# A change to a kernel

A Trainium2 kernel in raw Bass. Each change is traced through the code before it is run; then its result is given, and at the end why.

## The inputs

From the reference program:

~~~python
D_MODEL = 1024
BATCH = 1
SEQ = 256
DEPTH = 1
HEAD_DIM = 128
H_DELTA = D_MODEL // HEAD_DIM
DK_DELTA = HEAD_DIM
DV_DELTA = HEAD_DIM
CONV_WIDTH = 4
CHUNK = 64
H_DIFF = D_MODEL // HEAD_DIM
DH_DIFF = HEAD_DIM // 2
DV_DIFF = HEAD_DIM
Q_BLOCK = 128
N_BUCKETS = 32
MAX_DISTANCE = 128
N_EXPERTS = 32
TOP_K = 4
D_FF = D_MODEL
SWIGLU_LIMIT = 7.0
SWIGLU_ALPHA = 1.702
EXPERT_BLOCK = 256
EPS = 1e-6
W_DELTA_QK = H_DELTA * DK_DELTA
W_DELTA_V = H_DELTA * DV_DELTA
W_DIFF_QK = H_DIFF * 2 * DH_DIFF
W_DIFF_V = H_DIFF * DV_DIFF
CONV_CH = 2 * W_DELTA_QK + W_DELTA_V
IN_SPLITS = (W_DELTA_QK, W_DELTA_QK, W_DELTA_V, W_DELTA_V, H_DELTA, H_DELTA,
             W_DIFF_QK, W_DIFF_QK, W_DIFF_V, D_MODEL, D_MODEL)
D_IN = sum(IN_SPLITS)
kernel_name = 'hybrid_gdn_diffattn_moe_block'
_drawn_inputs = setup_inputs
def setup_inputs(seed: int = 0) -> dict:
    key = jax.random.key(seed)
    ks = jax.random.split(key, 24)
    def nrm(k, shape, scale):
        return scale * jax.random.normal(k, shape, jnp.float32)
    dt = jnp.exp(jax.random.uniform(ks[5], (DEPTH, H_DELTA), jnp.float32, math.log(1e-3), math.log(1e-1)))
    return {
        'x': nrm(ks[0], (BATCH, SEQ, D_MODEL), 1.0),
        'g_mix': 1.0 + nrm(ks[1], (DEPTH, D_MODEL), 0.02),
        'w_in': nrm(ks[2], (DEPTH, D_MODEL, D_IN), D_MODEL ** -0.5),
        'b_gate': nrm(ks[3], (DEPTH, 2, D_MODEL), 0.1),
        'conv_w': nrm(ks[4], (DEPTH, CONV_WIDTH, CONV_CH), CONV_WIDTH ** -0.5),
        'a_log': jnp.log(jax.random.uniform(ks[6], (DEPTH, H_DELTA), jnp.float32, 1.0, 16.0)),
        'dt_bias': dt + jnp.log(-jnp.expm1(-dt)),
        'g_delta_out': 1.0 + nrm(ks[7], (DEPTH, DV_DELTA), 0.02),
        'q_norm': 1.0 + nrm(ks[8], (DEPTH, DH_DIFF), 0.02),
        'k_norm': 1.0 + nrm(ks[9], (DEPTH, DH_DIFF), 0.02),
        'lambda_q1': nrm(ks[10], (DEPTH, DH_DIFF), 0.1),
        'lambda_k1': nrm(ks[11], (DEPTH, DH_DIFF), 0.1),
        'lambda_q2': nrm(ks[12], (DEPTH, DH_DIFF), 0.1),
        'lambda_k2': nrm(ks[13], (DEPTH, DH_DIFF), 0.1),
        'g_subln': 1.0 + nrm(ks[14], (DEPTH, DV_DIFF), 0.02),
        'rel_bias': nrm(ks[15], (N_BUCKETS, H_DIFF), 0.5),
        'w_o': nrm(ks[16], (DEPTH, D_MODEL, D_MODEL), D_MODEL ** -0.5),
        'g_ffn': 1.0 + nrm(ks[17], (DEPTH, D_MODEL), 0.02),
        'w_router': nrm(ks[18], (DEPTH, D_MODEL, N_EXPERTS), D_MODEL ** -0.5),
        'b_router': nrm(ks[19], (DEPTH, N_EXPERTS), 0.01),
        'w_up': nrm(ks[20], (DEPTH, N_EXPERTS, D_MODEL, 2 * D_FF), D_MODEL ** -0.5),
        'b_up': nrm(ks[21], (DEPTH, N_EXPERTS, 2 * D_FF), 0.02),
        'w_down': nrm(ks[22], (DEPTH, N_EXPERTS, D_FF, D_MODEL), D_FF ** -0.5),
        'b_down': nrm(ks[23], (DEPTH, N_EXPERTS, D_MODEL), 0.02),
    }
def setup_inputs(seed=0):
    import zlib
    import numpy as np
    out = dict(_drawn_inputs(seed))
    spreads = {}
    factors = {'lambda_q1': 5.385, 'b_up': 5.65, 'b_down': 6.483, 'g_delta_out': 3.145}
    for name, (base, spread) in spreads.items():
        noise = np.random.default_rng([zlib.crc32(name.encode()), seed]).standard_normal(out[name].shape)
        drawn = base * np.exp(spread * noise) if base else spread * noise
        out[name] = __import__('jax').numpy.asarray(drawn.astype(out[name].dtype))
    for name, factor in factors.items():
        out[name] = (out[name] * factor).astype(out[name].dtype)
    return out
~~~

## The kernel

This version passes the check below. Parts that the changes do not touch are left out, as marked.

~~~python
import math
from contextlib import ExitStack
import concourse.bass as bass
import numpy as np
from concourse import mybir
F32 = mybir.dt.float32
BF16 = mybir.dt.bfloat16
I32 = mybir.dt.int32
U32 = mybir.dt.uint32
ALU = mybir.AluOpType
ACT = mybir.ActivationFunctionType
AX_X = mybir.AxisListType.X
P = 128
EPS = 1e-6
LAM_INIT = 0.8 - 0.6 * math.exp(-0.3 * 0)
LIMIT = 7.0
ALPHA = 1.702
MAX_DISTANCE = 128
TOP_K = 4
SLOTS = 64
FUTURE = -1e30
def bucket_ranges(n_buckets, seq):
    exact = n_buckets // 2
    n = np.arange(seq)
    nf = np.maximum(n, 1).astype(np.float32)
    far = exact + (np.log(nf / exact) / math.log(MAX_DISTANCE / exact) * (n_buckets - exact)).astype(np.int32)
    b = np.where(n < exact, n, np.minimum(far, n_buckets - 1))
    return [(int(n[b == i].min()), int(n[b == i].max())) for i in range(n_buckets)]
def block_kernel(nc, x, g_mix, w_in, b_gate, conv_w, a_log, dt_bias, g_delta_out, q_norm, k_norm,
                 lambda_q1, lambda_k1, lambda_q2, lambda_k2, g_subln, rel_bias, w_o, g_ffn,
                 w_router, b_router, w_up, b_up, w_down, b_down, out):
    _, T, D = x.shape
    NB = T // P
    KC = D // P
    H = D // P
    E = w_router.shape[2]
    F = w_down.shape[2]
    NBUCK = rel_bias.shape[0]
    assert NB == 2 and KC == 8 and F == D and E == 32
    C_Q, C_K, C_V, C_Z, C_BA = 0, D, 2 * D, 3 * D, 4 * D
    C_QD = 4 * D + 2 * H
    C_KD, C_VD, C_GA, C_GB = C_QD + D, C_QD + 2 * D, C_QD + 3 * D, C_QD + 4 * D
    GROUPS = [C_K, C_Q, C_V, C_QD, C_KD, C_VD, C_Z, C_GA, C_GB]
    NPIECE = 2 * len(GROUPS)
    QD, KD, VD, Z, GA, GB = range(6)
    def w_place(n):
        return (8, 9, 6)[n % 3]
    NSLOT = 11
    PERIOD = 12
    TWICE = 5
    EARLY = {14: (0,), 15: (1,), 16: (2,), 17: (3, 4)}
    NEARLY = 5
    SLABS = 6 * E
    def slab_order():
        order = list(range(NSLOT))
        for s in range(NSLOT, SLABS, 6):
            behind = 5 if s < 48 else 3 if s < 66 else 1 if s < 90 else 0
            order += [s]
            order += range(s + 1, min(s + 6, SLABS))
            order.remove(s)
            order.insert(min(order.index(s + 1) + behind, len(order)) if s + 1 < SLABS else len(order), s)
        return order
    def occupant_before(s):
        return s - 6 if s % 6 == TWICE else s - PERIOD
    SLAB_ORDER = slab_order()
    assert sorted(SLAB_ORDER) == list(range(SLABS))
    COPIES = 32
    WARM = 20
    UP_ORDER = [(c, n) for c in range(6) for n in range(2)] + [(c, n) for n in range(2) for c in (6, 7)]
# ... lines 70 to 74 left out
    after = {}
    def put(i, *its):
        after.setdefault(i, []).extend(its)
# ... lines 78 to 104 left out
        put(22 + 2 * h, ("aw", h))
        put(23 + 2 * h, ("a2", h))
        put(24 + 2 * h, ("a3", h))
    for i in after:
        after[i].sort(key=lambda it: {"aw": 0, "a2": 0, "a1": 2}.get(it[0], 1))
    put(46, ("mt", 0), ("mt", 1))
    put(39, ("odn",))
    put(41, ("oan",))
    sched = []
    extra = {2: [("ba",)], 4: [("gc",)], 5: [("gr",)], 8: [("E",)], 12: [("nr", 0)], 19: [("kq", 0, 0)], 20: [("kq", 0, 1)],
             21: [("kq", 1, 0)], 22: [("kq", 1, 1)]}
    for t in range(24):
        sched.append(("tile", t))
        if 4 <= t < 20:
            sched.append(("nsum", t - 4))
        sched += extra.get(t, [])
    for i in range(48):
        sched.append(("pj", i // 2, i % 2))
        sched += after.get(i, [])
    USES_A = {"kq", "kt", "vt", "n2", "y1", "y2", "y3", "yt", "s1", "o0", "ks", "qs", "o1"}
    nA = {it: i for i, it in enumerate([it for it in sched if it[0] in USES_A])}
    nB = {it: i for i, it in enumerate([it for it in sched if it[0] in ("qt", "ktd")])}
    ROOTS = ["x", "k", "qd", "kd", "oa", "od", "r0", "r1"]
    ctx = ExitStack()
    with ctx:
        ctx.enter_context(nc.allow_non_contiguous_dma(reason="small parameter vectors"))
        def sb(name, shape, dt=F32):
            return ctx.enter_context(nc.sbuf_tensor(name, shape, dt))
        def sem(name):
            return ctx.enter_context(nc.semaphore(name))
        ring = sb("ring", [P, NSLOT, 4 * D])
        xt = sb("xt", [P, NB, D])
        hT = ring[:, 10, 0:2 * D].rearrange("p (c t) -> p c t", c=KC)
        buf_c = ring[:, 10, 2 * D:4 * D]
        buf_a = sb("buf_a", [P, 2 * D])
        buf_b = sb("buf_b", [P, 2 * D])
        consts = sb("consts", [P, 5, P])
        plan = sb("plan", [P, 768])
        ident, tri, negm, gdor, gsubr = (consts[:, i, :] for i in range(5))
        bup3 = sb("bup3", [96, 2 * D], BF16)
        wrt = sb("wrt", [P, KC, E])
        brow = sb("brow", [P, E])
        tri_b = sb("tri_b", [P, P], BF16)
        ones_b = sb("ones_b", [P, P], BF16)
        iota_s = sb("iota_s", [P, P])
        iota_e = sb("iota_e", [P, E])
        seleye = sb("seleye", [96, 160], BF16)
        selE = sb("selE", [96, SLOTS], BF16)
        ones = sb("ones", [P, 1])
        par = sb("par", [P, 112])
        wba = sb("wba", [P, KC, 2 * H])
        sm = sb("sm", [P, 600])
        nr_i = sb("nr_i", [1, 2], I32)
        def heads_of(ap):
            return ap.rearrange("p (b h j) -> p b h j", b=NB, h=H)
        kqT = ring[:, 0, :].rearrange("p (h b s j) -> p h b s j", h=H, b=NB, s=2)
        Vp = heads_of(ring[:, 1, 0:2 * D])
        EP = heads_of(ring[:, 1, 2 * D:])
# ... lines 163 to 178 left out
        sqb = ring[:, 4, 2304:3328].rearrange("p (i t) -> p i t", i=4)
        atq = ring[:, 4, 0:2 * D].rearrange("p (h t) -> p h t", h=H)
        atk = ring[:, 4, 2 * D:].rearrange("p (h t) -> p h t", h=H)
        NBU = 2 * D // 4
# ... lines 183 to 190 left out
        aT = [ring[:, 5, 2304 + 384 * i:2304 + 384 * (i + 1)].rearrange("p (k q) -> p k q", k=3) for i in range(2)]
        tmpg = [ring[:, 5, 3 * D + 512 * i:3 * D + 512 * (i + 1)] for i in range(2)]
        junk = ring[:, 7, 2 * D:3 * D]
        gbias = ring[:, 7, 0:2 * D].rearrange("p (g d) -> p g d", g=2)
        xn = buf_a[:, :].rearrange("p (b d) -> p b d", b=NB)
        qdt = xn
        OD = xn
        kdt = buf_b[:, :].rearrange("p (b d) -> p b d", b=NB)
        OA = kdt
        OA_h = heads_of(buf_b[:, :])
        OD_h = heads_of(buf_a[:, :])
        gz = buf_c[:, :].rearrange("p (b d) -> p b d", b=NB)
        gz_h = heads_of(buf_c[:, :])
        sq_c = gz
        mixT = hT
        pb = ctx.enter_context(nc.psum_tensor("pb", [P, 8, 512], F32))
        psA = pb[:, 2:4, :].rearrange("p b (h j) -> p (b h) j", h=4)
        psA2 = pb[:, 2:4, :].rearrange("p b (h s j) -> p (b h) s j", h=2, s=2)
        psA_f = pb[:, 2:4, :].rearrange("p b j -> p (b j)")
        psB = pb[:, 4:6, :].rearrange("p b (h j) -> p (b h) j", h=4)
        psG = pb[:, 2:6, :].rearrange("p b (h j) -> p (b h) j", h=4)
        r_dram = nc.dram_tensor("t5_rows", [8, COPIES, 384], F32)
        m_dram = nc.dram_tensor("m_blocks", [64, 1024], F32)
        t_dram = nc.dram_tensor("t_blocks", [64, 1024], F32)
        at = [0]
        def small(n=16):
            at[0] += n
            return sm[:, at[0] - n:at[0]]
        def small_bh():
            return small(16).rearrange("p (b h) -> p b h", b=2)
        ba_a, beta, t1, t2, gg, gc, egc, bhat, kinv, qeps, so, rsd, odss, oss = (small_bh() for _ in range(14))
        kx, kw, ow, ox = (small_bh() for _ in range(4))
# ... lines 223 to 240 left out
        GT = moe2[:, 1536:1792]
# ... lines 242 to 269 left out
        s_sq, s_nmm = sem("norm_squares_ready"), sem("norm_sums_done")
        s_bap, s_bact, s_bdve = sem("beta_a_projected"), sem("beta_a_act_steps"), sem("beta_a_dve_steps")
        s_ug, s_gcp, s_gc, s_grow = sem("g_ready"), sem("gc_summed"), sem("gc_ready"), sem("gc_rows_turned")
        s_kdd, s_kda, s_dif, s_dex = sem("kdec_difference"), sem("kdec_ready"), sem("decay_difference"), sem("decay_ready")
        s_psA, s_psAf = sem("psA_steps_done"), sem("psA_steps_taken")
        s_psB, s_psBf = sem("psB_steps_done"), sem("psB_steps_taken")
        s_mst, s_m32, s_tc, s_tst = sem("m_stored"), sem("m_blocks_loaded"), sem("inverse_blocks_ready"), sem("inverse_stored")
        s_t0 = [sem(f"inverse_loaded_{b}") for b in range(NB)]
        s_tc0 = sem("inverse_blocks_started")
        s_t0z, s_off, s_s0 = sem("t0_zeroed"), sem("m_diagonal_cleared"), sem("s0_ready")
        s_var, s_root = sem("variance_ready"), sem("inverse_root_ready")
        s_sqp, s_red = sem("qd_kd_squared"), sem("qd_kd_reduced")
        s_kds = sem("kd_scaled")
        s_lam = sem("lambda_ready")
        s_lg, s_nm, s_ex = sem("logits_done"), sem("row_max_ready"), sem("exp_done")
        s_aw, s_atr, s_aT = sem("attn_weights_ready"), sem("attn_transposed"), sem("attnT_ready")
        s_od, s_ode = sem("attn_output_done"), sem("attn_output_taken")
        s_oap, s_oar = sem("oa_squared"), sem("oa_reduced")
        s_gbl = sem("gate_bias_loaded")
        s_gs, s_gm, s_gd = sem("gate_tanh_done"), sem("gate_product_done"), sem("gain_product_done")
        s_mix, s_mtr, s_mixT = sem("mix_ready"), sem("mix_transposed"), sem("mixT_ready")
# ... lines 291 to 308 left out
        def w_piece(n):
            if n < NPIECE:
                c = GROUPS[n // 2] + 512 * (n % 2)
                return win[:, c:c + 512].rearrange("(k p) n -> p k n", p=P)
            return w_o[0][:, 512 * (n - NPIECE):512 * (n - NPIECE) + 512].rearrange("(k p) n -> p k n", p=P)
        def piece_at(n):
            return ring[:, w_place(n), :].rearrange("p (k n) -> p k n", n=512)
        def piece_count(n):
            return 16 * (n // 3 + 1)
        def slot(s):
            m = s % PERIOD
            return ring[:, TWICE if m == PERIOD - 1 else m, :]
        @block.sync
        def _(sp):
            def slab(s):
                e, j = s // 6, s % 6
                if j < 4:
                    return w_up[0, e][j * 2 * P:(j + 1) * 2 * P, :].rearrange("(p c) n -> p (c n)", c=2)
                return w_down[0, e][(j - 4) * 4 * P:(j - 3) * 4 * P, :].rearrange("(p c) n -> p (c n)", c=4)
            def consumed(r, s):
                e, j = s // 6, s % 6
                if j == 3:
                    sp.wait_ge(s_up, r * E + e + 1)
                elif j == 5:
                    sp.wait_ge(s_dn, r * E + e + 1)
                else:
                    sp.wait_ge(s_sused, r * (4 * E) + 4 * e + (1, 2, 3, 0, 4)[j])
            def load(s):
                sp.dma_start(slot(s), slab(s)).then_inc(s_slab[s % PERIOD], 16)
            sp.dma_start(rows2[0:8, :], g_mix[0:1].rearrange("a (t p) -> (a t) p", p=P)).then_inc(s_gmx, 16)
            def piece_used(n):
                if n < 6:
                    sp.wait_ge(s_pj, 4 * (n + 1))
                elif n < NPIECE:
                    sp.wait_ge(s_pj, 24 + no_b[((n - 6) // 2, 1, n % 2)] + 1)
                else:
                    sp.wait_ge(s_wo, n - NPIECE + 3)
# ... lines 346 to 360 left out
            for n in range(NPIECE + 2):
# ... lines 362 to 365 left out
                if n == 8:
                    sp.wait_ge(s_psAf, nA[("kq", 1, 1)] + 1)
                    for b in range(NB):
                        for d in range(4):
# ... lines 370 to 408 left out
        def _(pool):
            n = [0]
            def link(ins):
                n[0] += 1
                ins.then_inc(s_pool, 1)
                pool.wait_ge(s_pool, n[0])
            link(pool.memset(ident, 0.0))
            pool.affine_select(out=ident, in_=ident, compare_op=ALU.not_equal, fill=1.0, base=0, pattern=[[-1, P]], channel_multiplier=1).then_inc(s_ident, 1)
            pool.wait_ge(s_ident, 1)
            pool.memset(tri, 1.0)
            pool.memset(negm, 0.0)
            pool.memset(ones[:, :], 1.0)
            pool.memset(ones_b[:, :], 1.0)
            pool.memset(seleye[:, :], 0.0)
            link(pool.memset(tri_b[:, :], 1.0))
            pool.affine_select(out=tri, in_=tri, compare_op=ALU.is_ge, fill=0.0, base=0, pattern=[[1, P]], channel_multiplier=-1)
            pool.affine_select(out=negm, in_=negm, compare_op=ALU.is_ge, fill=FUTURE, base=0, pattern=[[1, P]], channel_multiplier=-1)
            link(pool.affine_select(out=tri_b[:, :], in_=tri_b[:, :], compare_op=ALU.is_gt, fill=0.0, base=0, pattern=[[1, P]], channel_multiplier=-1))
            for i in range(3):
                v = seleye[32 * i:32 * i + 32, :].rearrange("p (r e) -> p r e", e=32)
                link(pool.affine_select(out=v, in_=v, compare_op=ALU.not_equal, fill=1.0, base=0, pattern=[[0, 5], [-1, 32]], channel_multiplier=1))
# ... lines 430 to 436 left out
            link(ins)
            pool.dma_start(r_dram.ap(), rowbuf[:, None, 0:384].to_broadcast([8, COPIES, 384])).then_inc(s_t5st, 16)
            pool.wait_ge(s_piece[0], 16)
            pool.dma_start(bup_f[:, 0:NBU], b_up[0].rearrange("e (q f) -> (e q) f", q=4)).then_inc(s_bupld, 16)
# ... lines 441 to 484 left out
            for b in range(NB):
                pool.tensor_tensor(OA_h[:, b], OA_h[:, b], gdor[:, None, :].to_broadcast([P, H, P]), ALU.mult).then_inc(s_gd, 1)
            pool.wait_ge(s_mtr, 4)
            link(pool.memset(ys, 0.0))
# ... lines 489 to 492 left out
        def _(act_e):
            sc = nc.scalar
            n = [0]
            def link(ins):
                n[0] += 1
                ins.then_inc(s_act, 1)
                act_e.wait_ge(s_act, n[0])
# ... lines 500 to 509 left out
            def root(name, y, w):
                act_e.wait_ge(s_var, ROOTS.index(name) + 1)
                sc.activation(y, w, ACT.Sqrt).then_inc(s_root, 1)
            root("x", rr, rt2)
            act_e.wait_ge(s_piece[0], 16)
            act_e.dma_start(wba[:, :, :], win[:, C_BA:C_BA + 2 * H].rearrange("(k p) n -> p k n", p=P)).then_inc(s_wba, 16)
            act_e.dma_start(rowbuf[:, 384:384 + NBUCK], rel_bias.rearrange("b h -> h b")).then_inc(s_rbld, 16)
            act_e.dma_start(dtb, dt_bias[0:1, :].to_broadcast([P, H])).then_inc(s_small, 16)
# ... lines 518 to 520 left out
            def tok2(ap):
                return ap.rearrange("p (b j) -> p b j", b=2)
            def silu_out(t):
                return vT[:, t - 16, :].rearrange("p (b j) -> p b j", b=2) if t >= 16 else kqT[:, t % 8, :, t // 8, :]
            def conv_tanh(t):
                act_e.wait_ge(s_conv, t + 1)
                if t >= 3:
                    act_e.wait_ge(s_silu, t - 2)
                sc.activation(sg[:, t % 3, :], acc[:, t % 3, :], ACT.Tanh).then_inc(s_sig, 1)
            def square(t):
                act_e.wait_ge(s_silu, t + 1)
                if t >= 4:
                    act_e.wait_ge(s_nmm, t - 3)
                sc.activation(tok2(sqb[:, t % 4, :]), silu_out(t), ACT.Square).then_inc(s_sq, 1)
            def takeA(it, dst, src=psA):
                act_e.wait_ge(s_psA, nA[it] + 1)
                sc.copy(dst, src).then_inc(s_psAf, 1)
            def mix_taken(b, n_):
                act_e.wait_ge(s_mtr, 2 * b + n_ + 1)
                sc.copy(mixT[:, 4 * n_:4 * n_ + 4, b * P:(b + 1) * P], pb[:, 6 + n_, :].rearrange("p (c t) -> p c t", c=4)).then_inc(s_mixT, 1)
            def take_turned_weights(h):
                act_e.wait_ge(s_atr, h + 1)
                if h >= 2:
                    act_e.wait_ge(s_od, h - 1)
                sc.copy(aT[h % 2], pb[:, 6, 0:3 * P].rearrange("p (k q) -> p k q", k=3)).then_inc(s_aT, 1)
            for it in sched:
                if it[0] == "tile":
                    t = it[1]
                    act_e.wait_ge(s_pj, t + 1)
                    if t >= 3:
                        act_e.wait_ge(s_conv, t - 2)
                    sc.copy(raw[:, t % 3, :], pb[:, t % 2, 0:T]).then_inc(s_pjf, 1)
                    if t >= 1:
                        conv_tanh(t - 1)
                    if 2 <= t < 18:
                        square(t - 2)
                elif it[0] == "kt":
                    conv_tanh(23)
                elif it[0] == "ba":
                    act_e.wait_ge(s_bap, 1)
                    act_e.wait_ge(s_small, 32)
                    sc.activation(alog, alog, ACT.Exp)
                    sc.activation(t1, pb[:, 6, 384:416].rearrange("p (b n) -> p b n", b=2)[:, :, 0:H], ACT.Exp, scale=-1.0).then_inc(s_bact, 1)
                    act_e.wait_ge(s_bdve, 1)
                    link(sc.activation(t2, t2, ACT.Exp, scale=-1.0))
                    sc.activation(t2, t2, ACT.Ln, bias=1.0).then_inc(s_bact, 1)
                    act_e.wait_ge(s_lam, 1)
                    sc.activation(lamv[:, 0:2], lamv[:, 0:2], ACT.Exp).then_inc(s_lam, 1)
                elif it[0] == "gc":
                    act_e.wait_ge(s_gc, 1)
                    sc.activation(egc, gc, ACT.Exp).then_inc(s_bact, 1)
                elif it[0] == "E":
                    act_e.wait_ge(s_kdd, 1)
# ... lines 574 to 596 left out
                elif it[0] == "qt":
                    b = it[1]
                    act_e.wait_ge(s_psB, nB[it] + 1)
                    sc.copy(atq[:, :, b * P:(b + 1) * P], psB).then_inc(s_psBf, 1)
                elif it[0] == "pj" and it[2] == 1:
                    q = it[1]
# ... lines 603 to 612 left out
                    if g in (QD, KD):
                        sc.copy((qdt, kdt)[g][:, b, cols], src).then_inc(s_pjf, 1)
                    elif g == VD:
                        act_e.wait_ge(s_psAf, nA[("vt", 1)] + 1)
                        sc.copy(vd[:, b, cols], src).then_inc(s_pjf, 1)
                    else:
                        i = q - no_b[(Z, 0, 0)]
# ... lines 620 to 640 left out
                elif it[0] == "a3":
                    h = it[1]
                    act_e.wait_ge(s_od, h + 1)
                    for b in range(NB):
                        src = pb[:, 7, 256 * (h % 2) + b * P:256 * (h % 2) + (b + 1) * P]
                        sc.activation(junk[:, (h % 2) * 256 + b * P:(h % 2) * 256 + (b + 1) * P], src, ACT.Square, accum_out=odss[:, b, h:h + 1])
                    sc.copy(OD_h[:, :, h], pb[:, 7, 256 * (h % 2):256 * (h % 2) + 256].rearrange("p (b j) -> p b j", b=NB)).then_inc(s_ode, 1)
            for n_ in range(2):
                mix_taken(1, n_)
            def half_squares(b, n_):
                if b and n_:
                    act_e.wait_ge(s_x1q, 2)
                else:
                    act_e.wait_ge(s_x1, 2 * b + n_ + 1)
                sc.activation(moe2[:, 512 * n_:512 * n_ + 512], xt[:, b, 512 * n_:512 * n_ + 512], ACT.Square, accum_out=ssp[:, b, n_:n_ + 1]).then_inc(s_sst, 1)
            def take_turned(b, n_):
                act_e.wait_ge(s_xtr1, 2 * b + n_ + 1)
                sc.copy(x1T[:, 4 * n_:4 * n_ + 4, b * P:(b + 1) * P], pb[:, n_, :].rearrange("p (c t) -> p c t", c=4)).then_inc(s_x1T, 1)
            def root_of_squares(b):
                act_e.wait_ge(s_var, ROOTS.index(f"r{b}") + 1)
                act_e.wait_ge(s_sst, 2 * b + 2)
                sc.activation(rt2[:, b:b + 1], ssp[:, b, 1:2], ACT.Sqrt, bias=ss[:, b:b + 1], scale=1.0 / D).then_inc(s_root, 1)
# ... lines 663 to 674 left out
            def take_rows(k):
                act_e.wait_ge(s_gath, k + 1)
                act_e.wait_ge(s_xtr, 2 * k)
                sc.copy(xgt, pb[:, 3, :]).then_inc(s_xgt, 1)
            act_e.wait_ge(s_gath, 1)
            for i in range(2):
                sc.copy(sgm[:, 256 * i:256 * i + 256], pb[:, 3, 256 * i:256 * i + 256]).then_inc(s_xgt, 1)
            act_e.wait_ge(s_gtt, 1)
            sc.copy(GT, pb[:, 1, 0:T]).then_inc(s_GT, 1)
            act_e.wait_ge(s_plan, 1)
            nr = act_e.value_load(nr_i[0:1, 0:1], min_val=1, max_val=T // SLOTS)
            with act_e.Fori(0, nr) as r:
                with act_e.Fori(0, E) as e:
# ... lines 688 to 693 left out
                    act_e.wait_ge(s_comb, k + 1)
                    sc.copy(GT, pb[:, 2, 0:T]).then_inc(s_GT, 1)
                    for j in range(2):
                        act_e.wait_ge(s_actr, 2 * k + j + 1)
                        sc.copy(moe2[:, 512 + 256 * j:768 + 256 * j], pb[:, j, 0:256]).then_inc(s_actT, 1)
                    act_e.wait_ge(s_dn, k + 1)
                    sc.copy(ys, pb[:, 2, :]).then_inc(s_ys, 1)
            for b in range(NB):
                act_e.wait_ge(s_fin, 2 * b + 2)
                sc.copy(xt[:, b, 512:1024], pb[:, 5 + 2 * b, :]).then_inc(s_resa, 1)
                act_e.wait_ge(s_resa, b + 1)
                act_e.dma_start(out[0, b * P:(b + 1) * P, 512:1024], xt[:, b, 512:1024]).then_inc(s_out, 16)
        @block.vector
        def _(dve):
            v = nc.vector
            n = [0]
            def link(ins):
                n[0] += 1
                ins.then_inc(s_dve, 1)
                dve.wait_ge(s_dve, n[0])
            def roots(name, y, x_, w):
                v.reciprocal(w, x_).then_inc(s_var, 1)
                dve.wait_ge(s_root, ROOTS.index(name) + 1)
                link(v.tensor_tensor(w, y, y, ALU.mult))
                link(v.tensor_tensor(w, x_, w, ALU.mult))
                link(v.tensor_scalar(w, w, -0.5, 1.5, ALU.mult, ALU.add))
                link(v.tensor_tensor(y, y, w, ALU.mult))
# ... lines 721 to 723 left out
            for b in range(NB):
                v.tensor_scalar(xn[:, b, :], xt[:, b, :], rr[:, b:b + 1], None, ALU.mult).then_inc(s_xn, 1)
            dve.wait_ge(s_gmt, 1)
            link(v.tensor_copy(gmix_c, pb[:, 7, 0:8]))
            for i in range(4):
                b, c0 = i % 2, 4 * (i // 2)
                dve.wait_ge(s_tr, i + 1)
                v.tensor_tensor(hT[:, c0:c0 + 4, b * P:(b + 1) * P], pb[:, 2 + i, :].rearrange("p (c t) -> p c t", c=4),
                                gmix_c[:, c0:c0 + 4, None].to_broadcast([P, 4, P]), ALU.mult).then_inc(s_hT, 1)
            dve.wait_ge(s_ptr, 1)
            v.tensor_scalar(par[:, 0:96], pb[:, 6, 0:96], 0.5, None, ALU.mult)
# ... lines 735 to 739 left out
            def silu_out(t):
                return vT[:, t - 16, :].rearrange("p (b j) -> p b j", b=2) if t >= 16 else kqT[:, t % 8, :, t // 8, :]
            def tok2(ap):
                return ap.rearrange("p (b j) -> p b j", b=2)
            def conv(t):
                dve.wait_ge(s_pjf, t + 1)
                if t >= 3:
                    dve.wait_ge(s_silu, t - 2)
                a, src = acc[:, t % 3, :], raw[:, t % 3, :]
                tap = t ^ 8 if t < 16 else t
                link(v.tensor_scalar(a, src, conv_c[:, 3, tap:tap + 1], None, ALU.mult))
                for d in (1, 2, 3):
                    ins = v.scalar_tensor_tensor(out=a[:, d:], in0=src[:, 0:T - d], scalar=conv_c[:, 3 - d, tap:tap + 1], in1=a[:, d:], op0=ALU.mult, op1=ALU.add)
                    if d < 3:
                        link(ins)
                ins.then_inc(s_conv, 1)
                dve.wait_ge(s_conv, t + 1)
            def silu(t):
                dve.wait_ge(s_sig, t + 1)
                v.scalar_tensor_tensor(out=silu_out(t), in0=tok2(sg[:, t % 3, :]), scalar=1.0, in1=tok2(acc[:, t % 3, :]), op0=ALU.add, op1=ALU.mult).then_inc(s_silu, 1)
            def takeA(it):
                dve.wait_ge(s_psA, nA[it] + 1)
            def gate_product(q):
                g, b, n_ = items_b[q]
                i = q - no_b[(Z, 0, 0)]
                cols = slice(512 * n_, 512 * n_ + 512)
                dve.wait_ge(s_gs, i - 3)
                if g == GA:
                    v.scalar_tensor_tensor(out=gz[:, b, cols], in0=tmpg[i % 2], scalar=1.0, in1=gz[:, b, cols], op0=ALU.add, op1=ALU.mult).then_inc(s_gm, 1)
                else:
                    link(v.scalar_tensor_tensor(out=OD[:, b, cols], in0=tmpg[i % 2], scalar=1.0, in1=OD[:, b, cols], op0=ALU.add, op1=ALU.mult))
                    v.tensor_tensor(OD[:, b, cols], OD[:, b, cols], OA[:, b, cols], ALU.add).then_inc(s_mix, 1)
                    dve.sem_inc(s_gm, 1)
            def per_head(dst, col):
                for h in range(H):
                    ins = v.tensor_scalar(dst[:, h], psA[:, h], col[:, h:h + 1], None, ALU.mult)
                ins.then_inc(s_psAf, 1)
            for it in sched:
                if it[0] == "tile":
                    conv(it[1])
                    if it[1] >= 1:
                        silu(it[1] - 1)
                elif it[0] == "ba":
                    dve.wait_ge(s_bact, 1)
                    link(v.tensor_scalar(beta, t1, 1.0, None, ALU.add))
                    link(v.reciprocal(beta, beta))
                    psa = pb[:, 6, 384:416].rearrange("p (b n) -> p b n", b=2)[:, :, H:2 * H]
                    link(v.tensor_tensor(ba_a, psa, dtb[:, None, :].to_broadcast([P, NB, H]), ALU.add))
                    v.scalar_tensor_tensor(out=t2, in0=ba_a, scalar=-1.0, in1=ba_a, op0=ALU.mult, op1=ALU.max).then_inc(s_bdve, 1)
                    dve.wait_ge(s_lamld, 16 * 4)
                    link(v.tensor_tensor(lamrow[:, 0, :], lamrow[:, 0, :], lamrow[:, 1, :], ALU.mult))
                    link(v.tensor_tensor(lamrow[:, 2, :], lamrow[:, 2, :], lamrow[:, 3, :], ALU.mult))
# ... lines 792 to 794 left out
                    link(v.scalar_tensor_tensor(out=gg, in0=ba_a, scalar=0.0, in1=t2, op0=ALU.max, op1=ALU.add))
                    v.scalar_tensor_tensor(out=gg, in0=gg, scalar=-1.0, in1=alog[:, None, :].to_broadcast([P, NB, H]), op0=ALU.mult, op1=ALU.mult).then_inc(s_ug, 1)
                    dve.wait_ge(s_lam, 2)
                    link(v.tensor_tensor(lamc[:, 0:1], lamv[:, 1:2], lamv[:, 0:1], ALU.subtract))
                    link(v.tensor_scalar(lamc[:, 0:1], lamc[:, 0:1], -LAM_INIT, None, ALU.add))
                elif it[0] == "gc":
                    dve.wait_ge(s_gcp, 1)
                    v.tensor_copy(gc, pb[:, 6, 416:432].rearrange("p (b h) -> p b h", b=2)).then_inc(s_gc, 1)
                elif it[0] == "E":
                    dve.wait_ge(s_bact, 3)
                    dve.wait_ge(s_gc, 1)
                    v.tensor_scalar(negc, egc[:, 1, :], -1.0, None, ALU.mult)
                    dve.wait_ge(s_grow, 1)
                    dve.wait_ge(s_const, 1)
                    link(v.tensor_tensor(kdec, psG[:, 0:H, P - 1], gc[:, 0, :], ALU.subtract))
                    dve.sem_inc(s_kdd, 1)
                    for b in range(NB):
                        for h in range(H):
                            ins = v.scalar_tensor_tensor(out=EP[:, b, h], in0=psG[:, b * H + h], scalar=gc[:, b, h:h + 1], in1=negm, op0=ALU.subtract, op1=ALU.add)
                        ins.then_inc(s_dif, 1)
                elif it == ("nr", 0):
                    dve.wait_ge(s_nmm, 8)
                    link(v.tensor_scalar(kx, pb[:, 7, 0:16].rearrange("p (b h) -> p b h", b=2), EPS, None, ALU.add))
                    link(v.reciprocal(kw, kx))
                    link(v.tensor_tensor(bhat, beta, kw, ALU.mult))
                    roots("k", kinv, kx, kw)
                    link(v.tensor_tensor(kinv, kinv, kx, ALU.mult))
                elif it == ("nr", 1):
                    dve.wait_ge(s_nmm, 16)
                    link(v.tensor_scalar(qeps, pb[:, 6, 432:448].rearrange("p (b h) -> p b h", b=2), EPS, P * EPS, ALU.add, ALU.mult))
                elif it[0] == "kq":
                    _, b, hf = it
                    takeA(it)
                    dve.wait_ge(s_dex, 2)
                    for i in range(4):
                        h = 4 * hf + i
                        ins = v.scalar_tensor_tensor(out=Mt[:, b, h], in0=psA2[:, i, 0], scalar=bhat[:, b, h:h + 1], in1=EP[:, b, h], op0=ALU.mult, op1=ALU.mult)
                    link(ins)
# ... lines 833 to 882 left out
                elif it[0] == "nk":
# ... lines 884 to 888 left out
                    for b in range(NB):
                        kv = kdt[:, b, :].rearrange("p (g d) -> p g d", d=64)
                        v.tensor_tensor(kv, kv, rk[:, 16 * b:16 * b + 16, None].to_broadcast([P, 16, 64]), ALU.mult).then_inc(s_kds, 1)
                elif it[0] == "ktd":
                    b = it[1]
                    dve.wait_ge(s_psB, nB[it] + 1)
                    v.tensor_scalar(atk[:, :, b * P:(b + 1) * P], psB, qkn_c, None, ALU.mult).then_inc(s_psBf, 1)
                elif it[0] == "os":
                    dve.wait_ge(s_oap, it[1] + 1)
# ... lines 898 to 937 left out
                elif it[0] == "a1":
# ... lines 939 to 949 left out
                    link(v.tensor_reduce(mx[:, h % 2, 2:4], l[:, :, T:T + P], AX_X, ALU.max))
                    v.tensor_scalar(nmx[:, h % 2], mx[:, h % 2], -1.0, None, ALU.mult).then_inc(s_nm, 1)
                elif it[0] == "aw":
                    h = it[1]
# ... lines 954 to 965 left out
            def residual(b, n_):
                half_ = slice(512 * n_, 512 * n_ + 512)
                dve.wait_ge(s_wo, 2 * b + n_ + 1)
                v.tensor_tensor(xt[:, b, half_], xt[:, b, half_], pb[:, 2 + 2 * b + n_, :], ALU.add).then_inc(s_x1, 1)
            def inverse_rms(b):
                x_, y, w_ = ss[:, b:b + 1], rr[:, b:b + 1], rt2[:, b:b + 1]
                dve.wait_ge(s_sst, 2 * b + 2)
                link(v.scalar_tensor_tensor(out=lg[:, b, 0:1], in0=ssp[:, b, 1:2], scalar=1.0 / D, in1=x_, op0=ALU.mult, op1=ALU.add))
                dve.wait_ge(s_root, ROOTS.index(f"r{b}") + 1)
                link(v.reciprocal(y, w_))
                link(v.scalar_tensor_tensor(out=w_, in0=y, scalar=lg[:, b, 0:1], in1=y, op0=ALU.mult, op1=ALU.mult))
                link(v.tensor_scalar(w_, w_, -0.5, 1.5, ALU.mult, ALU.add))
                link(v.tensor_tensor(y, y, w_, ALU.mult))
            def first_square_mean(b):
                dve.wait_ge(s_sst, 2 * b + 1)
                v.tensor_scalar(ss[:, b:b + 1], ssp[:, b, 0:1], 1.0 / D, EPS, ALU.mult, ALU.add).then_inc(s_var, 1)
                dve.wait_ge(s_var, ROOTS.index(f"r{b}") + 1)
            def choose(b):
                dve.wait_ge(s_lr, b + 1)
                link(v.scalar_tensor_tensor(out=lg[:, b, :], in0=pb[:, 2 + b, 0:E], scalar=rr[:, b:b + 1], in1=brow[:, :], op0=ALU.mult, op1=ALU.add))
                link(v.max(top8[:, b, :], lg[:, b, :]))
                link(v.max_index(idx_u[:, b, :], top8[:, b, :], lg[:, b, :]))
                link(v.tensor_tensor(oh4[:, b], iota_e[:, None, :].to_broadcast([P, TOP_K, E]), idx_u[:, b, 0:TOP_K, None].to_broadcast([P, TOP_K, E]), ALU.is_equal))
                v.tensor_reduce(chob[:, b, :], oh4[:, b].rearrange("p j e -> p e j"), AX_X, ALU.max).then_inc(s_cho, 1)
                v.tensor_scalar(t4[:, b:b + 1], top8[:, b, 0:1], -1.0, None, ALU.mult).then_inc(s_top, 1)
            def gates():
                dve.wait_ge(s_tex, NB)
                link(v.reciprocal(s4, s4))
                link(v.tensor_tensor(wtop, wtop, s4[:, :, None].to_broadcast([P, NB, TOP_K]), ALU.mult))
                dve.wait_ge(s_cho, NB)
                link(v.tensor_tensor(oh4, oh4, wtop[:, :, :, None].to_broadcast([P, NB, TOP_K, E]), ALU.mult))
                link(v.tensor_reduce(gat, oh4.rearrange("p b j e -> p b e j"), AX_X, ALU.add))
            residual(0, 0)
            residual(0, 1)
            dve.wait_ge(s_ml, 16 * 3)
            v.tensor_tensor(wrt[:, :, :], wrt[:, :, :], gffn_c[:, :, None].to_broadcast([P, KC, E]), ALU.mult).then_inc(s_wrt, 1)
            first_square_mean(0)
            inverse_rms(0)
# ... lines 1004 to 1019 left out
            def select(col):
                for b in range(NB):
                    v.tensor_scalar(sel[:, b, :], iota_s[:, 0:SLOTS], posm[:, b, col], rr[:, b:b + 1], ALU.is_equal, ALU.mult).then_inc(s_sel, 1)
# ... lines 1023 to 1036 left out
            def take_gathered(i, bank):
                v.tensor_tensor(xg.rearrange("p (h j) s -> p j h s", h=2)[:, 2 * i:2 * i + 2],
                                pb[:, bank, 256 * i:256 * i + 256].rearrange("p (j h s) -> p j h s", j=2, h=2),
                                gffn_pairs.rearrange("p (h j) -> p j h", h=2)[:, 2 * i:2 * i + 2, :, None].to_broadcast([P, 2, 2, SLOTS]), ALU.mult).then_inc(s_xg, 1)
            for s_ in (s_glu, s_lin, s_actT):
                dve.sem_inc(s_, 2)
# ... lines 1043 to 1057 left out
            with dve.Fori(0, nr) as r:
                with dve.Fori(0, E) as e:
# ... lines 1060 to 1066 left out
                    for n_ in range(2):
                        cols = slice(256 * n_, 256 * n_ + 256)
                        dve.wait_ge((s_up0, s_up)[n_], k + 1)
                        pairs = pb[:, n_, :].rearrange("p (f two) -> p f two", two=2)
                        v.tensor_scalar(glu[:, cols], pairs[:, :, 0], LIMIT, None, ALU.min).then_inc(s_glu, 1)
                        v.tensor_scalar(lin[:, cols], pairs[:, :, 1], LIMIT, -LIMIT, ALU.min, ALU.max).then_inc(s_lin, 1)
                        dve.wait_ge(s_sgm, 2 * k + n_ + 1)
# ... lines 1074 to 1085 left out
        def _(pe):
# ... lines 1087 to 1090 left out
            pe.wait_ge(s_gmx, 16)
            nc.tensor.transpose(pb[:, 7, 0:8], rows2[0:8, :], ident[0:8, 0:8]).then_inc(s_gmt, 1)
            for i in range(4):
                b, c0 = i % 2, 4 * (i // 2)
# ... lines 1095 to 1098 left out
                if i == 0:
                    pe.wait_ge(s_par, 16 * 6)
                    nc.tensor.transpose(pb[:, 6, 0:96], par_rows[0:96, :], ident[0:96, 0:96])
                    nc.tensor.transpose(pb[:, 6, 128:146], rows2[0:18, :], ident[0:18, 0:18]).then_inc(s_ptr, 1)
            def mix_turn(b, n_):
                pe.wait_ge(s_mix, 2 * b + n_ + 1)
                if b:
                    pe.wait_ge(s_mixT, n_ + 1)
                else:
                    pe.wait_ge(s_ode, H)
                for c in range(4):
                    ins = nc.tensor.transpose(pb[:, 6 + n_, c * P:(c + 1) * P], OD[:, b, 512 * n_ + c * P:512 * n_ + (c + 1) * P], ident)
                ins.then_inc(s_mtr, 1)
            def startA(it):
                if nA[it]:
                    pe.wait_ge(s_psAf, nA[it])
            def heads(it, lhs, rhs):
                startA(it)
                for h in range(H):
                    ins = mm(psA[:, h], lhs(h), rhs(h), start=True, stop=True)
                ins.then_inc(s_psA, 1)
            for it in sched:
# ... lines 1121 to 1139 left out
                    for c in range(4 * hf, 4 * hf + 4):
                        ins = mm(pb[:, q % 2, :], hT[:, c, b * P:(b + 1) * P], piece_at(n)[:, c, :], start=(c == 0), stop=(c == KC - 1))
                    if hf:
                        ins.then_inc(s_pj, 1)
                elif it[0] == "nsum":
                    i = it[1]
                    pe.wait_ge(s_sq, i + 1)
                    if i == 0:
                        pe.wait_ge(s_const, 1)
                    for b in range(NB):
                        c = 432 * (i // 8) + b * H + i % 8
                        ins = mm(pb[:, 7 - i // 8, c:c + 1], sqb[:, i % 4, b * P:(b + 1) * P], ones[:, :], start=True, stop=True)
                    ins.then_inc(s_nmm, 1)
                elif it[0] == "ba":
                    pe.wait_ge(s_wba, 16)
                    pe.wait_ge(s_parc, 1)
                    for b in range(NB):
                        for c in range(KC):
                            ins = mm(pb[:, 6, 384 + 16 * b:400 + 16 * b], hT[:, c, b * P:(b + 1) * P], wba[:, c, :], start=(c == 0), stop=(c == KC - 1))
                    ins.then_inc(s_bap, 1)
                elif it[0] == "gc":
                    pe.wait_ge(s_ug, 1)
                    pe.wait_ge(s_const, 1)
                    for b in range(NB):
                        ins = mm(pb[:, 6, 416 + 8 * b:424 + 8 * b], tri, gg[:, b, :], start=True, stop=True)
                    ins.then_inc(s_gcp, 1)
                elif it[0] == "gr":
                    pe.wait_ge(s_gc, 1)
# ... lines 1168 to 1252 left out
                elif it[0] == "a3":
# ... lines 1254 to 1262 left out
                    mm(pb[:, 7, o_ + P:o_ + 2 * P], aT[h % 2][:, 1], val[1], start=False, stop=True)
                    mm(pb[:, 7, o_:o_ + P], aT[h % 2][:, 2], val[0], start=True, stop=True).then_inc(s_od, 1)
            def w_o_half(b, n_):
                if b == 0:
                    pe.wait_ge(s_piece[(NPIECE + n_) % 3], piece_count(NPIECE + n_))
                if n_ == 0:
                    pe.wait_ge(s_mixT, 2 * b + 2)
                for c in range(KC):
                    if b and n_ and c == 4:
                        turn(1, 0)
                    ins = mm(pb[:, 2 + 2 * b + n_, :], mixT[:, c, b * P:(b + 1) * P], piece_at(NPIECE + n_)[:, c, :], start=(c == 0), stop=(c == KC - 1))
                ins.then_inc(s_wo, 1)
            def turn(b, n_):
                pe.wait_ge(s_x1, 2 * b + n_ + 1)
                if b:
                    pe.wait_ge(s_x1T, n_ + 1)
                for c in range(4):
                    ins = nc.tensor.transpose(pb[:, n_, c * P:(c + 1) * P], xt[:, b, 512 * n_ + c * P:512 * n_ + (c + 1) * P], ident)
                ins.then_inc(s_xtr1, 1)
            def route(b, n_):
                if not (b and n_):
                    pe.wait_ge(s_x1T, 2 * b + n_ + 1)
                for c in range(4 * n_, 4 * n_ + 4):
                    if b and c in (4, 6):
                        pe.wait_ge(s_xTl, c // 2 - 1)
                    ins = mm(pb[:, 2 + b, 0:E], x1T[:, c, b * P:(b + 1) * P], wrt[:, c, :], start=(c == 0), stop=(c == KC - 1))
                if n_:
                    ins.then_inc(s_lr, 1)
            def awake(n, bank=2):
                for _ in range(n):
                    mm(pb[:, bank, :], ones_b[0:96, :], bup3[0:96, 0:512], start=True, stop=True)
            def open_sum(b):
                mm(pb[:, 5 + 2 * b, :], ident, xt[:, b, 512:1024], start=True, stop=True, skip_group_check=True)
# ... lines 1296 to 1328 left out
            def gather(k):
                for b in range(NB):
                    pe.wait_ge(s_sel, 2 * k + b + 1)
                    for n_ in range(2):
                        ins = mm(pb[64 * n_:64 * n_ + 64, 3, :], sel[:, b, :], xt[:, b, 512 * n_:512 * n_ + 512], start=(b == 0), stop=(b == NB - 1), skip_group_check=True)
                ins.then_inc(s_gath, 1)
            def turn_rows(rows, i, bank):
                for j in range(2):
                    at_ = 256 * i + j * P
                    ins = nc.tensor.transpose(pb[:, bank, at_:at_ + P], rows[:, 2 * P * i + j:2 * P * i + 2 * P:2], ident)
                ins.then_inc(s_xtr, 1)
            def combine_quarter(b, n_):
                rows = slice(64 * n_, 64 * n_ + 64)
                return mm(pb[:, 4 + 2 * b + n_, :], GT[rows, b * P:(b + 1) * P], ys[rows, :], start=False, stop=True, skip_group_check=True)
            def combine():
                for b in range(NB):
                    for n_ in range(2):
                        ins = combine_quarter(b, n_)
                return ins
# ... lines 1348 to 1418 left out
_INS = ["x", "g_mix", "w_in", "b_gate", "conv_w", "a_log", "dt_bias", "g_delta_out", "q_norm", "k_norm",
        "lambda_q1", "lambda_k1", "lambda_q2", "lambda_k2", "g_subln", "rel_bias", "w_o", "g_ffn",
        "w_router", "b_router", "w_up", "b_up", "w_down", "b_down"]
def kernel(**inputs):
# ... lines 1423 to 1426 left out
    for name in _INS:
        a = np.ascontiguousarray(inputs[name])
        arrays[f"in_{name}_dram"] = a
        args.append(nc.dram_tensor(f"in_{name}_dram", a.shape, mybir.dt.from_np(a.dtype), kind="ExternalInput").ap())
    o = nc.dram_tensor("out_dram", inputs["x"].shape, F32, kind="ExternalOutput").ap()
# ... lines 1432 to 1435 left out
~~~

## The check

Each version is built for the chip and then run in the instruction-level simulator with its race detector on. The run must end, and the outputs must be finite and agree with the reference within bounds. A version can fail by a data race, a semaphore race, a deadlock, NaN or inf, wrong values, a read of memory that it has not written, or a refusal by the build. The simulator fills memory that was never written with NaN and refuses most reads of bytes that still belong to an earlier tile.

## Change 1, to the kernel above

~~~diff
--- before.py
+++ after.py
@@ -111,8 +111,8 @@
     put(39, ("odn",))
     put(41, ("oan",))
     sched = []
-    extra = {2: [("ba",)], 4: [("gc",)], 5: [("gr",)], 8: [("E",)], 12: [("nr", 0)], 19: [("kq", 0, 0)], 20: [("kq", 0, 1)],
-             21: [("kq", 1, 0)], 22: [("kq", 1, 1)]}
+    extra = {2: [("ba",)], 3: [("bt",)], 5: [("gc",)], 6: [("gr",)], 9: [("E",)], 12: [("nc", 0)], 13: [("nt", 0)], 14: [("nr", 0)],
+             19: [("kq", 0, 0)], 20: [("nc", 1), ("kq", 0, 1)], 21: [("nt", 1), ("kq", 1, 0)], 22: [("kq", 1, 1)]}
     for t in range(24):
         sched.append(("tile", t))
         if 4 <= t < 20:
@@ -150,7 +150,7 @@
         iota_e = sb("iota_e", [P, E])
         seleye = sb("seleye", [96, 160], BF16)
         selE = sb("selE", [96, SLOTS], BF16)
-        ones = sb("ones", [P, 1])
+        pick = sb("pick", [P, 15])
         par = sb("par", [P, 112])
         wba = sb("wba", [P, KC, 2 * H])
         sm = sb("sm", [P, 600])
@@ -197,6 +197,8 @@
         OD = xn
         kdt = buf_b[:, :].rearrange("p (b d) -> p b d", b=NB)
         OA = kdt
+        ba_rows = [buf_b[0:2 * H, P * b:P * (b + 1)] for b in range(NB)]
+        norm_rows = [[buf_b[0:H, P * (2 + 2 * i + b):P * (3 + 2 * i + b)] for b in range(NB)] for i in range(2)]
         OA_h = heads_of(buf_b[:, :])
         OD_h = heads_of(buf_a[:, :])
         gz = buf_c[:, :].rearrange("p (b d) -> p b d", b=NB)
@@ -278,6 +280,8 @@
         s_tc0 = sem("inverse_blocks_started")
         s_t0z, s_off, s_s0 = sem("t0_zeroed"), sem("m_diagonal_cleared"), sem("s0_ready")
         s_var, s_root = sem("variance_ready"), sem("inverse_root_ready")
+        s_bar, s_brow = sem("beta_a_rows_summed"), sem("beta_a_rows_copied")
+        s_nrow, s_nt = sem("norm_rows_copied"), sem("norm_rows_turned")
         s_sqp, s_red = sem("qd_kd_squared"), sem("qd_kd_reduced")
         s_kds = sem("kd_scaled")
         s_lam = sem("lambda_ready")
@@ -417,7 +421,9 @@
             pool.wait_ge(s_ident, 1)
             pool.memset(tri, 1.0)
             pool.memset(negm, 0.0)
-            pool.memset(ones[:, :], 1.0)
+            pool.memset(pick[:, 0:7], 0.0)
+            pool.memset(pick[:, 8:15], 0.0)
+            pool.memset(pick[:, 7:8], 1.0)
             pool.memset(ones_b[:, :], 1.0)
             pool.memset(seleye[:, :], 0.0)
             link(pool.memset(tri_b[:, :], 1.0))
@@ -557,6 +563,16 @@
                 elif it[0] == "kt":
                     conv_tanh(23)
                 elif it[0] == "ba":
+                    act_e.wait_ge(s_bar, 1)
+                    for b in range(NB):
+                        ins = sc.copy(ba_rows[b], pb[64 * b:64 * b + 2 * H, 6, 0:P])
+                    ins.then_inc(s_brow, 1)
+                elif it[0] == "nc":
+                    act_e.wait_ge(s_nmm, 8 * it[1] + 8)
+                    for b in range(NB):
+                        ins = sc.copy(norm_rows[it[1]][b], pb[64 * b:64 * b + H, 7 - it[1], 0:P])
+                    ins.then_inc(s_nrow, 1)
+                elif it[0] == "bt":
                     act_e.wait_ge(s_bap, 1)
                     act_e.wait_ge(s_small, 32)
                     sc.activation(alog, alog, ACT.Exp)
@@ -779,7 +795,7 @@
                     conv(it[1])
                     if it[1] >= 1:
                         silu(it[1] - 1)
-                elif it[0] == "ba":
+                elif it[0] == "bt":
                     dve.wait_ge(s_bact, 1)
                     link(v.tensor_scalar(beta, t1, 1.0, None, ALU.add))
                     link(v.reciprocal(beta, beta))
@@ -813,14 +829,14 @@
                             ins = v.scalar_tensor_tensor(out=EP[:, b, h], in0=psG[:, b * H + h], scalar=gc[:, b, h:h + 1], in1=negm, op0=ALU.subtract, op1=ALU.add)
                         ins.then_inc(s_dif, 1)
                 elif it == ("nr", 0):
-                    dve.wait_ge(s_nmm, 8)
-                    link(v.tensor_scalar(kx, pb[:, 7, 0:16].rearrange("p (b h) -> p b h", b=2), EPS, None, ALU.add))
+                    dve.wait_ge(s_nt, 1)
+                    link(v.tensor_scalar(kx, pb[:, 7, 432:448].rearrange("p (b h) -> p b h", b=2), EPS, None, ALU.add))
                     link(v.reciprocal(kw, kx))
                     link(v.tensor_tensor(bhat, beta, kw, ALU.mult))
                     roots("k", kinv, kx, kw)
                     link(v.tensor_tensor(kinv, kinv, kx, ALU.mult))
                 elif it == ("nr", 1):
-                    dve.wait_ge(s_nmm, 16)
+                    dve.wait_ge(s_nt, 2)
                     link(v.tensor_scalar(qeps, pb[:, 6, 432:448].rearrange("p (b h) -> p b h", b=2), EPS, P * EPS, ALU.add, ALU.mult))
                 elif it[0] == "kq":
                     _, b, hf = it
@@ -1146,16 +1162,26 @@
                     pe.wait_ge(s_sq, i + 1)
                     if i == 0:
                         pe.wait_ge(s_const, 1)
-                    for b in range(NB):
-                        c = 432 * (i // 8) + b * H + i % 8
-                        ins = mm(pb[:, 7 - i // 8, c:c + 1], sqb[:, i % 4, b * P:(b + 1) * P], ones[:, :], start=True, stop=True)
+                    h = i % H
+                    for b in range(NB):
+                        ins = mm(pb[64 * b:64 * b + H, 7 - i // H, 0:P], pick[:, 7 - h:15 - h], sqb[:, i % 4, b * P:(b + 1) * P], start=(h == 0), stop=(h == H - 1), skip_group_check=True)
                     ins.then_inc(s_nmm, 1)
+                elif it[0] == "nt":
+                    pe.wait_ge(s_nrow, it[1] + 1)
+                    for b in range(NB):
+                        ins = nc.tensor.transpose(pb[:, 7 - it[1], 432 + H * b:432 + H * b + H], norm_rows[it[1]][b], ident[0:H, 0:H])
+                    ins.then_inc(s_nt, 1)
                 elif it[0] == "ba":
                     pe.wait_ge(s_wba, 16)
                     pe.wait_ge(s_parc, 1)
-                    for b in range(NB):
-                        for c in range(KC):
-                            ins = mm(pb[:, 6, 384 + 16 * b:400 + 16 * b], hT[:, c, b * P:(b + 1) * P], wba[:, c, :], start=(c == 0), stop=(c == KC - 1))
+                    for c in range(KC):
+                        for b in range(NB):
+                            ins = mm(pb[64 * b:64 * b + 2 * H, 6, 0:P], wba[:, c, :], hT[:, c, b * P:(b + 1) * P], start=(c == 0), stop=(c == KC - 1), skip_group_check=True)
+                    ins.then_inc(s_bar, 1)
+                elif it[0] == "bt":
+                    pe.wait_ge(s_brow, 1)
+                    for b in range(NB):
+                        ins = nc.tensor.transpose(pb[:, 6, 384 + 2 * H * b:384 + 2 * H * (b + 1)], ba_rows[b], ident[0:2 * H, 0:2 * H])
                     ins.then_inc(s_bap, 1)
                 elif it[0] == "gc":
                     pe.wait_ge(s_ug, 1)
~~~

### Trace

1. The hunks, in order.
   - `extra`: new items `bt` (tile 3), `nc`/`nt` (12/13 and 20/21). `gc`, `gr`, `E` and `("nr",0)` move later.
   - `ones` [P,1] becomes `pick` [P,15].
   - `ba_rows` and `norm_rows` are views of `buf_b`, partitions 0:16 and 0:8, columns 0:768.
   - Four new semaphores: `s_bar`, `s_brow`, `s_nrow`, `s_nt`.
   - Pool: three memsets of `pick`.
   - ACT: `ba` and `nc` copy PSUM rows to SBUF. The old `ba` body becomes `bt`.
   - DVE: `ba` is renamed `bt`. `nr` waits on `s_nt`, and k is read at bank 7 columns 432:448.
   - PE: `nsum` and `ba` write rows at partitions 0 and 64 of banks 7 and 6, columns 0:128. `nt` and `bt` transpose them back.

2. Does `pick[:, 7 - h:15 - h]` select row h? Column 7 alone is 1. h=0 takes 7:15 with the one at index 0; h=3 takes 4:12 with the one at index 3; h=7 takes 0:8 with the one at index 7. Every slice is 8 wide and inside 15. The memsets cover 0:7, 8:15 and 7:8, so all bytes are written. They precede linked Pool instructions, and PE waits `s_const` at i=0, as it did for `ones`. The line that raises `s_const` is left out.

3. Does the eight-step sum survive? The output is [8,128], with contraction over the 128 partitions of `sqb`. At h=0, `start` overwrites all 8 rows with zeros in rows 1..7; h=1..7 then add. For b=0 the quadrant is 0 and for b=1 it is 2. The Trainium skill's page on PSUM says that a first matmul clears bits over the bank times the quadrants written, so the two groups are independent.

4. Could another starting matmul hit that bank and quadrant while the sum is open? k runs i=0..7 at tiles 4..11 in bank 7. q runs i=8..15 at tiles 12..19 in bank 6. Bank 6 also takes `ba` (tile 2), `bt` (3) and `gc` (5), all before tile 12. `nt 1` writes bank 6 at tile 21, after i=15. `nt 0` writes bank 7 at tile 13, after i=7. Projection tiles use banks 0 and 1 (`pb[:, t % 2, 0:T]`), `psA` banks 2 and 3, `psG` banks 2 to 5. The body of `gr` is mostly left out; its visible consumer reads `psG`. No printed matmul breaks either sum.

5. `ba` now loops c outside and b inside, with two groups open in bank 6 at partitions 0:16 and 64:80. These are again quadrants 0 and 2, so the interleaving does no harm. The result row n holds `wba[:, c, n]` against tokens, rows 0:8 for beta and 8:16 for a. The transpose puts it at `384 + 16b`, the layout that `pb[:, 6, 384:416]` is read with, `[:, :, 0:H]` and `H:2H`.

6. Does `ba` overwrite columns 0:128 while DVE still reads `pb[:, 6, 0:96]` into `par`? PE holds `pe.wait_ge(s_parc, 1)`. That increment is in left-out lines after the read on the in-order DVE queue. This wait already guarded the same bank against collision, so the earlier read is covered if the increment signals its completion, as the name and order suggest.

7. Bank conflicts for the new reads. ACT `ba` reads bank 6 after `s_bar`; PE next writes bank 6 in `bt`, after `s_brow`. ACT then reads 384:416 after `s_bap`. DVE reads the same bank only after `s_bact` 1, so the two readers do not overlap. PE `gc` waits `s_ug`, which follows DVE's read. DVE reads 416:432 and raises `s_gc`; PE waits on it in `gr` before the q sums reach bank 6. ACT `nc 0` reads bank 7 after `s_nmm` 8 while PE moves to bank 6. `nt` waits `s_nrow`, and DVE waits `s_nt`. Each handover has its own semaphore.

8. In `bank 7`, `gmt` columns 0:8 were read by DVE before its `hT` products, and `nsum` 0 depends on projections of `hT`, so it lies behind that read.

9. Deadlock? PE `ba` (tile 2) raises `s_bar`; ACT `ba` copies; PE tile 3, then `bt` waits `s_brow`, which ACT raises before its tile 3. DVE `bt` follows `conv(3)` (`s_pjf` 4, ACT tile 3) and `silu(2)` (`s_sig` 3, ACT tile 3). ACT `bt` then needs `s_bap` and `s_bdve`, each from an engine already at `bt`. `s_bact` still counts t1, Ln, `egc`: 3, as `E` expects. `nc 0` after ACT tile 12 needs `s_nmm` 8; `nsum` 7 needs square 7, issued at ACT tile 9. `nc 1` needs 16; square 15 is issued at ACT tile 17, and PE's `nsum` 15 precedes tile 20. `("nr",0)` at 14 follows `nt 0` at 13, and its `roots("k")` partner on ACT sits under the same item. `bhat` is first needed at `kq`, tile 19. `("nr",1)` is not in `extra`, so it comes after tile 23, behind `nt 1`. No cycle.

10. Is `buf_b` free during tiles 2 to 21? Printed users are `kdt` and `OA`, both from the projection phase. `vT` might have been a candidate, but `vd` waits for `("vt", 1)` before its write and the `kdt` copy shows no such wait, which points to `vT` sharing `vd`, not `buf_b`. Some early aliases are left out, so full certainty is not available. For the later overwrite, ACT writes `kdt` only after a projection matmul that PE issues after `nt 1`; matmuls complete in program order, so PE has read `norm_rows` by then. The slices 0:128, 128:256, then 256..768 are disjoint.

11. Legality. ACT reads PSUM partitions 64:80 or 64:72 and writes SBUF partitions 0:16 or 0:8. It is one input and one output, fp32, each starting on a quadrant. The transposes have both operands at partition 0, with `ident[0:16,0:16]` or `ident[0:8,0:8]` matching K, the shape pattern of `rows2[0:8, :]`. Matmul outputs at partition 64 are a legal column position, as in `gather`. Moving width is 128 columns.

12. Values. `kx` reads `(b h)` from `432 + 8b`, and `qeps` reads the same layout in bank 6; `nt` writes `432 + H*b`, so heads and blocks agree. `square` counts are unchanged: `s_nmm` still rises once per i, so reuse of `sqb[t % 4]` is guarded as before. The tensor grows by 56 bytes per partition, and four semaphores are added; the semaphore total cannot be formed from the printed lines. Any other use of `ones` would be in left-out lines.

13. No printed line fails. The riskiest access is the q sum held open in bank 6 over eight tiles, closed by `gc` lying at tile 5 and `nt 1` at 21. Next is scratch in `buf_b`, closed by the late first write of `kdt`. The forecast is a pass, with the remainder on unseen aliases.

Verdict before the run: it passes the check (chance of passing: 83 in 100).

### Result

The version passed the check. It also gave the right result on a Trainium2 chip.

## Why change 1 passed

A near version failed with a data race:

~~~text
PsumBankConflict: PSUM bank conflict (core 0): PE WRITE(pb) and the earlier PE WRITE(pb) both use PSUM bank 6, partitions 0-31, and nothing orders them: the earlier instruction is PE instruction #88 and engine PE is only synchronized with PE instructions through #79. PSUM collision: two Tensor Engine matmuls from different row tiles (stationary operands at SBUF partitions 0 and 64, tiling mode 32x128) write the same PSUM bank quadrant (partitions 0-127 and 0-127) without ordering. The PE array runs different row tiles of one tiling mode concurrently; on trn2 this is NRT error 1004 (PSUM_COLLISION) at 4 or more fp32 columns per matmul and silently wrong sums at 1-2 columns.
[cut]
~~~

From that version to this one:

~~~diff
--- before.py
+++ after.py
@@ -198,6 +198,6 @@
         kdt = buf_b[:, :].rearrange("p (b d) -> p b d", b=NB)
         OA = kdt
-        ba_rows = [buf_b[64 * b:64 * b + 2 * H, 0:P] for b in range(NB)]
-        norm_rows = [[buf_b[64 * b:64 * b + H, P * (i + 1):P * (i + 2)] for b in range(NB)] for i in range(2)]
+        ba_rows = [buf_b[0:2 * H, P * b:P * (b + 1)] for b in range(NB)]
+        norm_rows = [[buf_b[0:H, P * (2 + 2 * i + b):P * (3 + 2 * i + b)] for b in range(NB)] for i in range(2)]
         OA_h = heads_of(buf_b[:, :])
         OD_h = heads_of(buf_a[:, :])
@@ -1170,6 +1170,5 @@
                     pe.wait_ge(s_nrow, it[1] + 1)
                     for b in range(NB):
-                        at_ = slice(64 * b, 64 * b + H)
-                        ins = nc.tensor.transpose(pb[:, 7 - it[1], 432 + H * b:432 + H * b + H], norm_rows[it[1]][b], ident[at_, at_])
+                        ins = nc.tensor.transpose(pb[:, 7 - it[1], 432 + H * b:432 + H * b + H], norm_rows[it[1]][b], ident[0:H, 0:H])
                     ins.then_inc(s_nt, 1)
                 elif it[0] == "ba":
@@ -1183,6 +1182,5 @@
                     pe.wait_ge(s_brow, 1)
                     for b in range(NB):
-                        at_ = slice(64 * b, 64 * b + 2 * H)
-                        ins = nc.tensor.transpose(pb[:, 6, 384 + 2 * H * b:384 + 2 * H * (b + 1)], ba_rows[b], ident[at_, at_])
+                        ins = nc.tensor.transpose(pb[:, 6, 384 + 2 * H * b:384 + 2 * H * (b + 1)], ba_rows[b], ident[0:2 * H, 0:2 * H])
                     ins.then_inc(s_bap, 1)
                 elif it[0] == "gc":
~~~

The place most easily broken is the pair of transposes in `bt` and `nt`. Both blocks' transposes write all 128 partitions of one bank, 6 for `bt`, and PE issues them back to back with no wait between.

What keeps them safe is that both stationary operands start at SBUF partition 0: `ba_rows = [buf_b[0:2 * H, P * b:P * (b + 1)] for b in range(NB)]`, with `ident[0:2 * H, 0:2 * H]`; `norm_rows` likewise uses `buf_b[0:H, ...]`. The two blocks differ by column, so both transposes sit in one row tile and PE's queue order suffices.

In the near version block b lay at partition `64 * b`. Its message names operands "at SBUF partitions 0 and 64, tiling mode 32x128", writing bank 6 without ordering. The bank and operands fit `bt` (likely that pair; `("nt", 1)` also writes bank 6).

The rule is in the message and in the Trainium skill's PSUM page: different row tiles may not access one bank at the same time.

The row sums in `nsum` and `ba` start at PSUM partitions 0 and 64, which are column tiles over disjoint quadrants; the page allows those in one bank.

The trace in hindsight. Step 11 decided it: "The transposes have both operands at partition 0". It treats this as legality and never states the row-tile hazard that partition 0 avoids, so the main risk was closed by its fact but not by its rule. Step 13 ranked the held q sum and the `buf_b` scratch as riskiest; the near version's run points to the transposes.



Steps 2, 4, 6, 9, 10 and 12 leaned on left-out lines: the `s_const` and `s_parc` increments, the `gr` body, the ACT partner of `roots("k")` (which step 9 states as fact), the early aliases of `buf_b`, and other uses of `ones`. Step 10's placing of `vT` is a guess. The pass settles these doubts for the simulator; the chip result was right as well.

To carry over. When small matmuls or transposes issued back to back write one PSUM bank quadrant, compare the start partitions of their SBUF operands: different row tiles of one tiling mode need ordering between them or separate banks or quadrants, while one row tile needs neither.
